# A change to a kernel

A Trainium2 kernel in raw Bass. Each change is traced through the code before it is run; then its result is given, and at the end why.

## The inputs

From the reference program:

~~~python
D_MODEL = 1024
BATCH = 1
SEQ = 1024
DEPTH = 1
DEC_BATCH = 1
DEC_SEQ = 64
PAST_LEN = 512
CHUNK = 64
D_MIX = D_MODEL
RW_WIDTH = D_MIX // 2
RW_HD = 64
RW_HEADS = RW_WIDTH // RW_HD
RW_W_RANK = 64
RW_A_RANK = 64
RW_G_RANK = 128
RW_COLS = 3 * RW_WIDTH + RW_W_RANK + RW_A_RANK + RW_G_RANK
RW_GN_EPS = 64e-5
DA_WIDTH = D_MIX - RW_WIDTH
DA_HEADS = 4
DA_HD = 64
DA_VD = 2 * DA_HD
DA_COLS = 3 * DA_WIDTH
DA_SCALE = 1.0 / math.sqrt(DA_HD)
ROT_DIM = DA_HD // 4
ROPE_THETA = 500000.0
Q_BLOCK = 128
IN_COLS = RW_COLS + DA_COLS
PEER_HEADS = 8
PEER_NKEYS = 128
PEER_N = PEER_NKEYS * PEER_NKEYS
PEER_DK = 256
PEER_HALF = PEER_DK // 2
PEER_TOPK = 16
PEER_BLOCK = 128
LN_EPS = 1e-5
ALPHA = (2.0 * DEPTH) ** 0.25
BETA = (8.0 * DEPTH) ** -0.25
kernel_name = 'hymba_rwkv7_diffattn_peer_stream_step'
~~~

The reference program's inputs, by name, type and shape:

~~~text
x_prompt: float32 [1, 1024, 1024]
x_sample: float32 [1, 64, 1024]
cache_k: float32 [1, 1, 512, 4, 128]
cache_v: float32 [1, 1, 512, 4, 128]
state_wkv: float32 [1, 1, 8, 64, 64]
state_shift: float32 [1, 1, 1, 1792]
ln_in_g: float32 [1024]
ln_in_b: float32 [1024]
w_in: float32 [1, 1024, 3328]
shift_mu: float32 [1, 1792]
rw_w0: float32 [1, 512]
rw_w2: float32 [1, 64, 512]
rw_a0: float32 [1, 512]
rw_a2: float32 [1, 64, 512]
rw_g2: float32 [1, 128, 512]
rw_kk: float32 [1, 512]
rw_ka: float32 [1, 512]
rw_rk: float32 [1, 8, 64]
rw_lnx_g: float32 [1, 512]
rw_lnx_b: float32 [1, 512]
da_lq1: float32 [1, 64]
da_lk1: float32 [1, 64]
da_lq2: float32 [1, 64]
da_lk2: float32 [1, 64]
da_subln_g: float32 [1, 128]
w_out: float32 [1, 1024, 1024]
ln1_g: float32 [1, 1024]
ln1_b: float32 [1, 1024]
peer_wq: float32 [1, 1024, 2048]
peer_subkeys: float32 [1, 8, 2, 128, 128]
peer_u: float32 [1, 16384, 1024]
peer_v: float32 [1, 16384, 1024]
ln2_g: float32 [1, 1024]
ln2_b: float32 [1, 1024]
~~~

## The kernel

This version passes the check below. Parts that the changes do not touch are left out, as marked.

~~~python
from contextlib import ExitStack
import math
import numpy as np
import concourse.bass as bass
from concourse import mybir
F32 = mybir.dt.float32
I32 = mybir.dt.int32
BF16 = mybir.dt.bfloat16
U32 = mybir.dt.uint32
ALU = mybir.AluOpType
ACT = mybir.ActivationFunctionType
AX = mybir.AxisListType
P = 128
D = 1024
KT = D // P
SEQ, DEC, PAST = 1024, 64, 512
CH = 64
HD = 64
RW = 512
NJ = RW // P
RW_COLS = 1792
DA = 512
ROT = 16
THETA = 500000.0
# ... lines 25 to 31 left out
SEG = 256
NCH = SEG // CH
NT = SEG // P
PIECE = 4
U_ROWS = 8
V_ROWS = 11
BESIDE = 20
QUAD = 32
EIGHTH = 8
MU, W0, A0, KKW, KAW, RKW, LXG, LXB, SHIFT, SUBG, LNG, LNB = 0, 14, 18, 22, 26, 30, 34, 38, 42, 56, 57, 65
NPAR = 73
# ... lines 43 to 48 left out
        self.n, self.sample, self.start, self.width = n, sample, start, width
        self.rows = min(width, P)
        self.tiles = (width + P - 1) // P
        self.chunks = width // CH
        self.last = sample or start + width == SEQ
# ... lines 54 to 59 left out
def main_steps(s):
    steps = [("embed", s, 0)]
# ... lines 62 to 126 left out
def cuts(kind, s, j):
# ... lines 128 to 135 left out
    if kind == "attn":
        steps = [("qkv", 4 / s.tiles, 0.5 / s.tiles)] * s.tiles + [("rope", 1, 1.5)]
# ... lines 138 to 176 left out
def ring_homes():
# ... lines 178 to 180 left out
    last, homes = [None] * (V_ROWS + U_ROWS), []
# ... lines 182 to 185 left out
        last[place] = n
# ... lines 187 to 203 left out
class Tally:
    def __init__(self, eng, own):
        self.eng, self.own, self.seen, self.made = eng, own, {}, 0
    def next(self, sem, n=1):
        self.seen[sem.name] = self.seen.get(sem.name, 0) + n
        self.eng.wait_ge(sem, self.seen[sem.name])
# ... lines 210 to 213 left out
    def link(self, ins):
        self.made += 1
        ins.then_inc(self.own, 1)
        self.eng.wait_ge(self.own, self.made)
    def told(self, ins, sem):
        ins.then_inc(sem, 1)
        self.next(sem)
def build(nc, ins, outs):
# ... lines 222 to 224 left out
    with ctx:
# ... lines 226 to 232 left out
        def part(*shape):
# ... lines 234 to 239 left out
        ident = part(P)
        eye2 = part(HD)
        ones2 = part(P)
        mean2 = part(P)
# ... lines 244 to 249 left out
        par = part(NPAR)
# ... lines 251 to 253 left out
        eps_gn = sb("eps_gn", [P, 1])
# ... lines 255 to 263 left out
        hT = sb("hT", [P, KT, SEG])
        mixT = sb("mixT", [P, KT, SEG])
        wts = sb("wts", [P, 2, KT, 3 * P])
        wl_al = sb("wl_al", [P, SEG])
        gate_in = sb("gate_in", [P, SEG])
        prev = sb("prev", [P, 2, 14])
        state = sb("state", [P, 2, NJ, HD])
        idx = sb("idx", [P, 2, NT, SLOTS], I32)
        gates = sb("gates", [P, 2, NT, SLOTS])
        idx_t = sb("idx_t", [P, 2, NT, P], I32)
# ... lines 274 to 276 left out
        dots = sb("dots", [P, SLOTS])
        wgt = sb("wgt", [P, SLOTS])
        wgt_t = sb("wgt_t", [P, P])
        spread_w = sb("spread_w", [P, 2, P // QUAD, EIGHTH, QUAD])
# ... lines 281 to 287 stand in the diff
            n = int(np.prod(shape))
            a = arena[:, top[0]:top[0] + n]
            top[0] += n
            assert top[0] <= ARENA, top[0]
            if len(shape) == 1:
                return a
            names = "abcd"[:len(shape)]
            kw = {c: v for c, v in zip(names[1:], shape[1:])}
            return a.rearrange(f"p ({' '.join(names)}) -> p {' '.join(names)}", **kw)
        top[0] = 3000 + NT * D
# ... lines 298 to 303 left out
        raw2 = carve(2, SEG + 1)
        dif = carve(SEG)
        top[0] = 3000
        x_in = carve(NT, D)
        top[0] = 0
        raw = carve(3, SEG + 1)
        delta = carve(SEG)
        lw = carve(SEG)
        cum = carve(SEG)
        a_t = carve(SEG)
        dec_n = carve(SEG)
        kk = carve(SEG)
        early_end = top[0] = max(top[0], 5 * SEG + 2 * NCH * CH + 3 * NCH * CH + SEG)
# ... lines 317 to 321 left out
        yraw = carve(SEG)
        assert top[0] <= early_end
        top[0] = early_end
        rkv = carve(3, SEG)
        g_t = carve(SEG)
        dec_i = carve(NCH, CH + 1)
# ... lines 328 to 333 stand in the diff
        bonus = carve(SEG)
        lt_ab = carve(NCH, 2, CH)
        mk_ak = carve(NCH, 2, CH)
        xt = carve(NCH, CH)
        p1s, us, s_out = (rkk[:, i * HD:(i + 1) * HD] for i in range(3))
        keysT = carve(SEQ)
        vals = carve(KT, P)
        qT = carve(SEG)
        qk = carve(NT, 2 * P)
        o_sq = carve(P)
        probs = carve(2, SEQ)
        by_cos, by_sin = (probs[:, 0, 512 * i:512 * i + NT * 4 * ROT].rearrange("p (g d) -> p g d", d=ROT) for i in range(2))
# ... lines 346 to 350 left out
        ss = carve(NT)
        rms = carve(NT)
# ... lines 353 to 356 left out
        qsT = carve(2, SEG)
# ... lines 358 to 360 left out
        scores = carve(NT, 2 * PH, NK)
        v16 = carve(NT, 2 * PH, TOPK)
# ... lines 363 to 366 left out
        t16 = carve(NT, PH, TOPK)
# ... lines 368 to 375 left out
        i16 = carve(NT, 2 * PH, TOPK).bitcast(U32)
        pos = carve(NT, PH, TOPK).bitcast(U32)
        posb = carve(4, PH * TOPK).bitcast(U32)
        skT = carve(2 * PH, NK)
        idx_f = carve(NT, SLOTS)
        top[0] = 9600
        lam_work = carve(HD)
        lam_in = carve(4, HD)
        pm = ctx.enter_context(nc.psum_tensor("pm", [P, 6, 512], F32))
        pacc = ctx.enter_context(nc.psum_tensor("pacc", [P, 2, 512], F32))
# ... lines 386 to 392 stand in the diff
            oT_full oT_read rms_ready h1_twin wset m_read q_full q_read qs_full qs_read idx_ready
            shift_full shift_read shift_stored idx_turned folded idx_t_ready u_used v_summed gelu_done
            weight_ready weight_turned spread_ready f_read mv2s sd2s y_ready y_stored lnm_in
            max_exp exp_ready topk_done""".split()
        S = {n: sem(n) for n in names}
# ... lines 398 to 400 left out
        PER_SEG_MAIN = 2 + NJ
        def enter(eng, me, kind, s, j):
            place = {"embed": 0, "rwkv": 1 + j, "attn": 1, "project": 1 + NJ}[kind]
            attn = NJ * s.n + {"embed": 0, "rwkv": 0, "attn": j, "project": NJ}[kind]
# ... lines 405 to 409 left out
        def leave(eng, me, chain="main"):
            eng.drain().then_inc(S[("abar_" if chain == "attn" else "bar_") + me], 1)
# ... lines 412 to 438 left out
        def sl(s, t):
            return slice(t * P, t * P + s.rows)
        def cols(s, c):
            return slice(c * CH, c * CH + CH)
        def halves():
            return (slice(0, HD), slice(HD, P))
        def x_rows(s, t):
            src = ins["x_sample"] if s.sample else ins["x_prompt"]
            return src[0, s.start + t * P:s.start + t * P + s.rows, :]
        RAW = ((1, 0), (2, 2), (0, 1))
        def column(k, x):
            return wts[:, k % 2, :, x * P:(x + 1) * P]
# ... lines 451 to 456 left out
        SETS = []
# ... lines 458 to 462 left out
        HOME = {x: i for i, x in enumerate(SETS[:2 * NJ + 1 + 9])}
        def set_number(kind, s, j, i=0):
            return s.n * (2 * NJ + 1) + 9 * pass_number(s, i if kind in ("out", "q") else 0) + HOME[kind, j]
        def weights_in(k):
            return 16 * (k // 2 + 1)
        @block.sync
        def _(sp):
            tl = Tally(sp, None)
            loaded = [0]
            def load_set(k):
                if k < len(SETS):
                    n = set_width(*SETS[k])
                    src = ins["sets"][HOME[SETS[k]], :, 0:KT * n].rearrange("p (k n) -> p k n", n=n)
                    sp.dma_start(wts[:, k % 2, :, 0:n], src).then_inc(S[f"w{k % 2}"], 16)
# ... lines 477 to 484 left out
            for kind, s, j in sp_steps:
                out_k, out_v = (k_s, v_s) if s.sample else (k_p, v_p)
                if kind == "embed":
# ... lines 488 to 490 left out
                    for t in range(s.tiles):
                        sp.dma_start(x_in[0:s.rows, t, :], x_rows(s, t)).then_inc(S[f"x_in{t}"], 16)
                        if t == 0:
                            if s.n == 0:
                                sp.dma_start(block_in[:, :], ins["block"]).then_inc(S["const_in"], 16)
                                sp.dma_start(lam_in[:, :, :], ins["lams"].rearrange("p (a b) -> p a b", b=HD)).then_inc(S["const_in"], 16)
                    if s.n == 0:
# ... lines 498 to 503 left out
                        sp.dma_start(state[:, 1, :, :], ins["state"].rearrange("p (j v) -> p j v", j=NJ)).then_inc(S["late_in"], 16)
# ... lines 505 to 522 left out
                elif kind == "attn":
# ... lines 524 to 539 left out
                    if not s.sample:
                        sp.dma_start(kt_d[j, :, s.past:s.past + s.width], keysT[:, s.past:s.past + s.width]).then_inc(S["kt_stored"], 16)
# ... lines 542 to 623 left out
        def _(act):
# ... lines 625 to 629 left out
            def spread_block(g, b):
# ... lines 631 to 636 left out
                src = wgt_t[:, 0:quads * QUAD].rearrange("p (a b) -> p a b", b=QUAD)[:, :, b * EIGHTH:(b + 1) * EIGHTH]
                act.activation(diagonal(n % 2, quads, b), src, ACT.Copy).then_inc(S["spread_ready"], 1)
# ... lines 639 to 645 left out
            def extra(kind, g):
# ... lines 647 to 652 left out
                elif kind == "close":
# ... lines 654 to 656 left out
                    if g > 0:
                        rows = TILES[g - 1][0].rows
                        tl.next(S["mv2s"])
                        act.activation(sd2[0:rows, :], mv2[0:rows, 1:2], ACT.Sqrt, bias=eps_ln[0:rows, :]).then_inc(S["sd2s"], 1)
# ... lines 661 to 671 left out
            def mixing(steps):
                for kind, s, j in steps:
                    if kind == "embed":
                        enter(act, "act", kind, s, j)
                        for t in range(s.tiles):
                            tl.next(S["mv"])
                            act.activation(sd1[0:s.rows], mv1[0:s.rows, 1:2], ACT.Sqrt, bias=eps_ln[0:s.rows, :]).then_inc(S["sd"], 1)
                            for i in range(2):
# ... lines 680 to 682 left out
                                for k in range(4 * i, 4 * i + 4):
                                    x = act.activation(hT[:, k, sl(s, t)], pm[:, i, k % 4 * P:k % 4 * P + s.rows], ACT.Identity,
                                                       bias=par[:, LNB + k:LNB + k + 1], scale=par[:, LNG + k:LNG + k + 1])
                                x.then_inc(S["t_read"], 1)
                            yield "tile"
                        if s.n == 0:
                            act.wait_ge(S["const_in"], 32)
                            act.activation(prev[:, 1, :], par[:, SHIFT:SHIFT + 14], ACT.Copy)
# ... lines 691 to 695 left out
                        for x in range(2):
                            copy_row(raw2[:, x, :], pm[:, 2 + x, 0:s.width], s, 12 + x, "lora_full").then_inc(S["lora_read"], 1)
                        yield "lora"
                        tl.next(S["lora_mixed"])
                        act.activation(wl_al[0:64, 0:s.width], wl_al[0:64, 0:s.width], ACT.Tanh)
                        act.activation(gate_in[:, 0:s.width], gate_in[:, 0:s.width], ACT.Sigmoid)
                        leave(act, "act")
                        yield "end"
                    elif kind == "rwkv":
                        w = s.width
                        for x, bank in RAW:
                            copy_row(raw[:, x, :], pm[:, bank, 0:w], s, 4 * x + j, "raw_full").then_inc(S["raw_read"], 1)
                        enter(act, "act", kind, s, j)
                        tl.next(S["lo_full"])
                        act.activation(lw[:, 0:w], pm[:, 0, 0:w], ACT.Sigmoid, bias=par[:, W0 + j:W0 + j + 1]).then_inc(S["lo_sig"], 1)
                        tl.next(S["lo_full"])
                        act.activation(a_t[:, 0:w], pm[:, 2, 0:w], ACT.Sigmoid, bias=par[:, A0 + j:A0 + j + 1]).then_inc(S["lo_sig"], 1)
                        tl.next(S["lo_full"])
                        act.activation(g_t[:, 0:w], pm[:, 1, 0:w], ACT.Copy).then_inc(S["lo_sig"], 1)
# ... lines 715 to 721 stand in the diff
                        yield "decay"
                        yield "grams"
                        tl.next(S["tok_full"])
                        act.activation(tok[:, 0:2, 0:s.chunks, :],
                                       pm[:, 1, :].rearrange("p (x c n) -> p x c n", x=2, c=NCH)[:, :, 0:s.chunks, :],
                                       ACT.Copy).then_inc(S["tok_read"], 1)
                        tl.next(S["tok_full"])
                        act.activation(tok[:, 2, 0:s.chunks, :], pm[:, 2, 0:w].rearrange("p (c n) -> p c n", n=CH),
                                       ACT.Copy).then_inc(S["tok_read"], 1)
                    elif kind == "levels":
                        for l in range(1, 6):
                            tl.next(S["z_full"])
                            act.activation(zs[:, 0:s.chunks, :], pm[:, 1, 0:s.width].rearrange("p (c n) -> p c n", n=CH),
                                           ACT.Copy).then_inc(S["z_read"], 1)
                            if l < 5:
                                tl.next(S["xm_full"])
                                act.activation(xm[:, 0:s.chunks, :], pm[:, 2, 0:s.width].rearrange("p (c n) -> p c n", n=CH),
                                               ACT.Copy).then_inc(S["x_ready"], 1)
                            tl.next(S["xz_full"])
                            act.activation(xt[:, 0:s.chunks, :], pm[:, 0, 0:s.width].rearrange("p (c n) -> p c n", n=CH),
                                           ACT.Copy).then_inc(S["xt_ready"], 1)
                            yield "level"
                    elif kind == "chunks":
                        w = s.width
                        st = state[:, 1 if s.sample else 0, j, :]
                        for c in range(s.chunks):
                            tl.next(S["p1_full"])
                            act.activation(p1s, pm[:, 0, 0:HD], ACT.Copy).then_inc(S["p1_read"], 1)
                            yield "p1"
                            tl.next(S["u_full"])
                            act.activation(us, pm[:, 1, 0:HD], ACT.Copy).then_inc(S["u_read"], 1)
                            yield "u"
                            tl.next(S["s_full"])
                            act.activation(st, pm[:, 2, 0:HD], ACT.Copy, scale=dec_i[:, c, CH:CH + 1]).then_inc(S["st_new"], 1)
                            if c == s.chunks - 1:
                                tl.next(S["y_full"])
                                act.activation(yraw[:, 0:w], pm[:, 0, SEG:SEG + w], ACT.Copy).then_inc(S["y_read"], 1)
# ... lines 759 to 765 stand in the diff
                        leave(act, "act")
                        yield "variance"
                        yield "end"
                    elif kind == "attn":
# ... lines 770 to 776 left out
                        for t in range(s.tiles):
                            tl.next(S["qkT_full"])
                            bank = 5 - 2 * t
                            act.activation(qT[:, sl(s, t)], pm[:, bank, 0:s.rows], ACT.Copy, scale=DA_SCALE).then_inc(S["qkT_read"], 1)
                            act.activation(keysT[:, s.past + t * P:s.past + t * P + s.rows], pm[:, bank, P:P + s.rows],
                                           ACT.Copy).then_inc(S["qkT_read"], 1)
                        yield "rope"
                        for t in range(s.tiles):
                            r, nk = s.rows, s.past + t * P + s.rows
                            for which in maps(s, t):
                                yield "scores"
                                tl.next(S["max_ready"])
                                for c in which:
                                    x = act.activation(probs[0:r, c, 0:nk], score_map(s, t, c), ACT.Exp, bias=negm[0:r, c:c + 1],
# ... lines 791 to 794 left out
                            for b in range((nb + 3) // 4):
                                bank = 5 - 2 * b
# ... lines 797 to 811 left out
                        act.activation(rms[0:r, 0:s.tiles], ss[0:r, 0:s.tiles], ACT.Sqrt, bias=eps_ln[0:r, :], scale=1.0 / P).then_inc(S["rms_ready"], 1)
                        yield "scale"
                        tl.next(S["oT_full"])
                        act.activation(mixT[:, NJ + j, 0:s.width], pm[:, 4, P:P + s.width], ACT.Copy, scale=sub_scale[:, :]).then_inc(S["oT_read"], 1)
# ... lines 816 to 823 left out
                    elif kind == "norm":
                        for t in s.passes[j]:
                            tl.next(S["mv"])
                            act.activation(sd3[0:s.rows], mv3[0:s.rows, 1:2], ACT.Sqrt, bias=eps_ln[0:s.rows, :]).then_inc(S["sd"], 1)
# ... lines 828 to 853 left out
                    elif kind == "topk":
# ... lines 855 to 864 left out
                        if j == s.tiles - 1:
                            leave(act, "act")
            interleave({c: mixing(STEPS[c]) for c in STEPS}, u_part, v_part, extra)
        @block.tensor
        def _(pe):
# ... lines 870 to 873 left out
            def dense(out, lhs, rhs, more=False):
                for k in range(KT):
                    x = pe.matmul(out, lhs(k), rhs(k), start=(k == 0), stop=(k == KT - 1 and not more))
                return x
            def transpose_tile(s, t, src, bank, later):
                for i in range(2):
                    if later:
                        tl.next(S["t_read"])
                    for k in range(4):
                        x = pe.transpose(pm[:, bank + i, k * P:k * P + s.rows], src[0:s.rows, (4 * i + k) * P:(4 * i + k + 1) * P],
                                         ident[0:s.rows, 0:s.rows])
                    x.then_inc(S["t_full"], 1)
            def per_head(bank, col, width, lhs, rhs, start=True, stop=True):
# ... lines 887 to 892 stand in the diff
            def u_part(g, q, part):
                pass
            def v_part(g, q, c):
                n = pieces_before(g) + q
# ... lines 897 to 900 left out
                for k in range(PIECE):
# ... lines 902 to 907 left out
                    x = pe.matmul(pacc[out, c, :], spread_w[:, blocks % 2, quad, place % EIGHTH, :], row[:, c * 512:(c + 1) * 512],
                                  start=(place == 0), stop=(place == QUAD - 1), skip_group_check=True)
                    if c == 1:
                        x.then_inc(S["v_summed"], 1)
            def extra(kind, g):
                if kind == "open" and g > 0:
# ... lines 914 to 916 left out
                    pe.wait_ge(S["weight_ready"], g)
                    if folds(g - 1) == 1:
                        x = pe.transpose(pacc[:, 0, 0:rows], wgt[0:rows, :], ident[0:rows, 0:rows])
                    else:
                        for h in halves():
                            x = pe.matmul(pacc[h, 0, 0:rows], wgt[h, 0:u_slots(g - 1)], ident[h, h], start=True, stop=True, skip_group_check=True)
                    x.then_inc(S["weight_turned"], 1)
            def raw_row(s, j, x, bank):
                k = set_number("rwkv", s, j)
                pe.wait_ge(S[f"w{k % 2}"], weights_in(k))
                dense(pm[:, bank, 0:s.width], lambda n: column(k, x)[:, n, :], lambda n: hT[:, n, 0:s.width]).then_inc(S["raw_full"], 1)
            def mixing(steps):
                for kind, s, j in steps:
                    if kind == "embed":
                        enter(pe, "pe", kind, s, j)
                        k0 = set_number("embed", s, 0)
                        for t in range(s.tiles):
                            tl.next(S["h_ready"])
                            transpose_tile(s, t, x_in[:, t, :], 0, t > 0)
                            yield "tile"
                        if s.n > 0:
                            old = SEGMENTS[s.n - 1]
                            for t in range(old.tiles):
                                pe.wait_ge(S["idx_ready"], old.first_tile + t + 1)
                                x = pe.transpose(pm[:, 5, t * P:t * P + old.rows], idx_f[0:old.rows, t, :], ident[0:old.rows, 0:old.rows])
                            x.then_inc(S["idx_turned"], old.tiles)
                        tl.next(S["t_read"], 2)
                        pe.wait_ge(S[f"w{k0 % 2}"], weights_in(k0))
                        for x in range(2):
                            dense(pm[:, 2 + x, 0:s.width], lambda k: column(k0, x)[:, k, :], lambda k: hT[:, k, 0:s.width]
                                  ).then_inc(S["lora_full"], 1)
                        leave(pe, "pe")
                        yield "lora"
                        yield "end"
                    elif kind == "rwkv":
                        w = s.width
                        if j == 0:
# ... lines 954 to 956 left out
                            for x, bank in RAW:
                                raw_row(s, j, x, bank)
                        enter(pe, "pe", kind, s, j)
                        c = slice(j * P, (j + 1) * P)
                        for bank, m, x in ((0, lora_wa[0:64, c], wl_al[0:64, 0:w]), (2, lora_wa[64:128, c], wl_al[64:128, 0:w]),
                                           (1, lora_g[:, c], gate_in[:, 0:w])):
                            tl.next(S["raw_read"])
                            pe.matmul(pm[:, bank, 0:w], m, x, start=True, stop=True).then_inc(S["lo_full"], 1)
# ... lines 965 to 975 stand in the diff
                        for c in range(s.chunks):
                            x = per_head(2, c * P, P, kt[:, cols(s, c)], kr[:, c].rearrange("p a t -> p (a t)"))
                        x.then_inc(S["g_full"], 1)
                        for c in range(s.chunks):
                            per_head(0, c * CH, CH, kr[:, c, 0, :], bt[:, cols(s, c)])
                        pe.matmul(pm[:, 0, SEG:SEG + w], ones2[:, :], rkk[:, 0:w], start=True, stop=True).then_inc(S["g_full"], 1)
                        yield "grams"
                        tl.next(S["g_read"])
                        for n, src in enumerate((kt, bt)):
                            for c in range(s.chunks):
                                for h in halves():
                                    x = pe.matmul(pm[h, 1, n * SEG + c * CH:n * SEG + (c + 1) * CH], src[h, cols(s, c)], ident[h, h],
                                                  start=True, stop=True, skip_group_check=True)
                        x.then_inc(S["tok_full"], 1)
                        tl.next(S["g_read"])
                        for c in range(s.chunks):
                            for h in halves():
                                x = pe.matmul(pm[h, 2, cols(s, c)], rkv[h, 2, cols(s, c)], ident[h, h],
                                              start=True, stop=True, skip_group_check=True)
                        x.then_inc(S["tok_full"], 1)
                        tl.next(S["join_ready"])
                        tl.next(S["tok_read"], 2)
                    elif kind == "levels":
                        for l in range(1, 6):
# ... lines 1000 to 1003 left out
                            x.then_inc(S["z_full"], 1)
# ... lines 1005 to 1017 left out
                    elif kind == "chunks":
                        st = state[:, 1 if s.sample else 0, j, :]
                        tl.next(S["xt_ready"])
                        for c in range(s.chunks):
# ... lines 1022 to 1024 left out
                            per_head(0, 0, HD, mk_ak[:, c, 0, :], tok[:, 2, c, :], False, True).then_inc(S["p1_full"], 1)
                            yield "p1"
                            tl.next(S["p1_read"])
                            per_head(1, 0, HD, xt[:, c, :], p1s).then_inc(S["u_full"], 1)
                            pe.matmul(pm[:, 2, 0:HD], ident[:, :], st, start=True, stop=False, skip_group_check=True)
                            per_head(2, 0, HD, tok[:, 0, c, :], tok[:, 2, c, :], False, False)
                            per_head(0, SEG + c * CH, CH, st, kr[:, c, 1, :], True, False)
                            per_head(0, SEG + c * CH, CH, tok[:, 2, c, :], mk_ak[:, c, 1, :], False, False)
                            yield "u"
                            tl.next(S["u_read"])
                            per_head(2, 0, HD, tok[:, 1, c, :], us, False, True).then_inc(S["s_full"], 1)
                            x = per_head(0, SEG + c * CH, CH, us, lt_ab[:, c, 1, :], False, True)
# ... lines 1037 to 1040 left out
                        w = s.width
                        tl.next(S["y_read"])
                        pe.matmul(pm[:, 2, 0:w], mean2[:, :], yraw[:, 0:w], start=True, stop=True).then_inc(S["mean_full"], 1)
                        if s.last:
                            for h in halves():
                                x = pe.matmul(pm[h, 0, 0:HD], st[h], ident[h, h], start=True, stop=True)
                            x.then_inc(S["out_full"], 1)
                        elif j + 1 < NJ:
# ... lines 1049 to 1065 stand in the diff
                    elif kind == "attn":
                        enter(pe, "pe", kind, s, j)
                        k0 = set_number("attn", s, j)
                        pe.wait_ge(S[f"w{k0 % 2}"], weights_in(k0))
                        for t in range(s.tiles):
                            dense(pm[0:s.rows, 3 + t, 0:3 * P], lambda k: hT[:, k, sl(s, t)],
                                  lambda k: wts[:, k0 % 2, k, :]).then_inc(S["qkv_full"], 1)
                            yield "qkv"
                        for t in range(s.tiles):
                            tl.next(S["roped"])
                            for n in range(2):
                                x = pe.transpose(pm[:, 5 - 2 * t, n * P:n * P + s.rows], qk[0:s.rows, t, n * P:(n + 1) * P],
                                                 ident[0:s.rows, 0:s.rows])
# ... lines 1079 to 1083 left out
                        for t in range(s.tiles):
# ... lines 1085 to 1087 left out
                            for which in maps(s, t):
                                if which == (1,):
                                    tl.next(S["half_ready"])
                                for c in which:
                                    hc = halves()[c]
                                    for n in range(0, nk, 512):
                                        m = min(512, nk - n)
                                        bank = 3 + (c if len(which) > 1 else n // 512)
# ... lines 1096 to 1122 left out
                    elif kind == "project":
                        if j == 0:
                            enter(pe, "pe", kind, s, j)
                        for i in range(3):
                            k0 = set_number("out", s, i, j)
                            pe.wait_ge(S[f"w{k0 % 2}"], weights_in(k0))
# ... lines 1129 to 1142 left out
                    elif kind == "query":
                        def query(c):
                            k0 = set_number("q", s, c // 3, j)
                            if c % 3 == 0:
                                pe.wait_ge(S[f"w{k0 % 2}"], weights_in(k0))
                            dense(pm[:, c % 2, own], lambda k: column(k0, c % 3)[:, k, :], lambda k: hT[:, k, own]).then_inc(S["q_full"], 1)
# ... lines 1149 to 1165 left out
                        if s.last:
                            pe.transpose(pm[0:14, 4, 0:P], prev[:, 1 if s.sample else 0, :], ident[:, :]).then_inc(S["shift_full"], 1)
                    elif kind == "topk":
# ... lines 1169 to 1171 left out
                        if s.sample:
# ... lines 1173 to 1175 left out
                            for f, h in enumerate(halves()):
                                pe.matmul(pm[h, 4, 0:n], ident[0:s.rows, 0:s.rows], idx_f[0:s.rows, j, f * n:(f + 1) * n], start=True, stop=True,
                                          skip_group_check=True)
# ... lines 1179 to 1187 left out
        def _(v):
# ... lines 1189 to 1210 left out
            def layer_norm(x, stats, mv, sd, r, gain, said, dev, ready, src=None, landed=False):
                src = x if src is None else src
# ... lines 1213 to 1241 left out
            def extra(kind, g):
# ... lines 1243 to 1246 left out
                elif kind == "close":
# ... lines 1248 to 1252 left out
                    if g < len(TILES):
# ... lines 1254 to 1258 left out
                        v.tensor_tensor(wgt[:, 0:n], dots[:, 0:n], gates[:, seg.n % 2, t, 0:n], ALU.mult).then_inc(S["weight_ready"], 1)
# ... lines 1260 to 1262 left out
            def mixing(steps):
                for kind, s, j in steps:
                    if kind == "embed":
# ... lines 1266 to 1275 left out
                        for x, dst in enumerate((wl_al, gate_in)):
                            tl.next(S["lora_read"])
                            shift(dst[:, 0:s.width], raw2[:, x, :], s.width, par[:, MU + 12 + x:MU + 13 + x], dif)
                        v.drain().then_inc(S["lora_mixed"], 1)
                        leave(v, "dve")
                        yield "end"
                    elif kind == "rwkv":
                        enter(v, "dve", kind, s, j)
                        w = s.width
# ... lines 1285 to 1290 left out
                        for x, bank in RAW:
                            tl.next(S["raw_read"])
                            c = 4 * x + j
                            shift(rkv[:, x, 0:w], raw[:, x, :], w, par[:, MU + c:MU + c + 1], delta)
                            if x == 1:
# ... lines 1296 to 1301 stand in the diff
                        tl.next(S["lo_sig"], 2)
                        tl.link(v.tensor_scalar(delta[:, 0:w], a_t[:, 0:w], par[:, KAW + j:KAW + j + 1], one_minus_ka[:, j:j + 1], ALU.mult, ALU.add))
# ... lines 1304 to 1313 stand in the diff
                        tl.link(v.tensor_tensor(kr[:, 0:s.chunks, 1, :], chunked(R), dec_i[:, 0:s.chunks, 1:CH + 1], ALU.mult))
                        tl.link(v.tensor_tensor(kt[:, 0:w], K, dec_n[:, 0:w], ALU.mult))
                        tl.told(v.tensor_tensor(bt[:, 0:w], sq[:, 0:w], dec_n[:, 0:w], ALU.mult), S["kr_ready"])
                        n = s.chunks
                        def gram(bank, width):
                            return pm[:, bank, 0:n * width].rearrange("p (c t) -> p c t", t=width)
                        mask = causal[:, :, :].rearrange("p a t -> p (a t)")[:, None, :].to_broadcast([P, n, P])
                        yield "grams"
                        tl.next(S["g_full"])
                        tl.told(v.tensor_tensor(lt_ab[:, 0:n].rearrange("p c a t -> p c (a t)"), gram(1, P), mask, ALU.mult), S["g_read"])
                        tl.next(S["g_full"])
                        tl.told(v.tensor_tensor(mk_ak[:, 0:n].rearrange("p c a t -> p c (a t)"), gram(2, P), mask, ALU.mult), S["g_read"])
                        tl.next(S["g_full"])
                        eye = eye2[:, None, :].to_broadcast([P, n, CH])
                        tl.link(v.tensor_tensor(xm[:, 0:n, :], gram(0, CH), first_lo[:, None, :].to_broadcast([P, n, CH]), ALU.mult))
                        tl.link(v.tensor_tensor(xm[:, 0:n, :], xm[:, 0:n, :], eye, ALU.add))
                        tl.link(v.tensor_tensor(xt[:, 0:n, :], lt_ab[:, 0:n, 0, :], lower[:, 0, None, :].to_broadcast([P, n, CH]), ALU.mult))
                        tl.told(v.tensor_tensor(xt[:, 0:n, :], xt[:, 0:n, :], eye, ALU.add), S["x_first"])
                        tl.told(v.tensor_tensor(joins[:, :, 0:n, :], lt_ab[:, None, 0:n, 0, :].to_broadcast([P, 5, n, CH]),
                                                lower[:, 1:6, None, :].to_broadcast([P, 5, n, CH]), ALU.mult), S["join_ready"])
                        tl.told(v.tensor_tensor(bonus[:, 0:w], pm[:, 0, SEG:SEG + w], V, ALU.mult), S["bon_read"])
# ... lines 1335 to 1337 left out
                    elif kind == "chunks":
                        w = s.width
# ... lines 1340 to 1342 left out
                            yield "state"
                        yield "mean"
                        tl.next(S["mean_full"])
                        tl.link(v.tensor_tensor(yraw[:, 0:w], yraw[:, 0:w], pm[:, 2, 0:w], ALU.subtract))
# ... lines 1347 to 1354 stand in the diff
                        yield "end"
                    elif kind == "attn":
                        enter(v, "dve", kind, s, j)
                        for t in range(s.tiles):
                            yield "qkv"
                        r = s.rows
                        for t in range(s.tiles):
                            tl.next(S["qkv_read"])
                            x = qk[0:r, t, :].rearrange("p (g d) -> p g d", d=HD)[:, :, 0:ROT].rearrange("p g (a d) -> p g a d", a=2)
                            for i, out in enumerate((by_cos, by_sin)):
                                factor = rope[0:r, s.first_tile + t, None, None, 8 * i:8 * i + 8].to_broadcast([r, 4, 2, 8])
                                tl.link(v.tensor_tensor(out[0:r, 4 * t:4 * t + 4, :].rearrange("p g (a d) -> p g a d", a=2), x, factor, ALU.mult))
                        x, g = qk[0:r, 0:s.tiles, :].rearrange("p t (g d) -> p (t g) d", d=HD), slice(0, 4 * s.tiles)
# ... lines 1368 to 1482 left out
def rope_tables():
    half = ROT // 2
    pos = np.concatenate([np.arange(SEQ), PAST + np.arange(DEC)]).astype(np.float32)
    inv = np.power(np.float32(THETA), -np.arange(half, dtype=np.float32) * np.float32(2.0 / ROT)).astype(np.float32)
# ... lines 1487 to 1519 left out
def kernel(**inputs):
# ... lines 1521 to 1524 left out
    for name in _INS:
        arrays[f"in_{name}"] = np.ascontiguousarray(inputs[name])
        ins[name] = nc.dram_tensor(f"in_{name}", arrays[f"in_{name}"].shape, F32, kind="ExternalInput").ap()
# ... lines 1528 to 1534 left out
    for name, x in laid.items():
        arrays[f"in_{name}"] = np.ascontiguousarray(x, dtype=np.float32)
        ins[name] = nc.dram_tensor(f"in_{name}", arrays[f"in_{name}"].shape, F32, kind="ExternalInput").ap()
# ... lines 1538 to 1541 left out
~~~

## The check

Each version is built for the chip and then run in the instruction-level simulator with its race detector on. The run must end, and the outputs must be finite and agree with the reference within bounds. A version can fail by a data race, a semaphore race, a deadlock, NaN or inf, wrong values, a read of memory that it has not written, or a refusal by the build. The simulator fills memory that was never written with NaN and refuses most reads of bytes that still belong to an earlier tile. The race detector takes semaphore waits and drains, with what follows from them, as order. Queue order serves between TensorE's matmuls and transposes, except in the row-tile case below; on another engine it does not order a compute instruction's write after an earlier compute instruction's read, whatever the distance. It also counts as data races, when nothing orders them, two engines on one PSUM bank and 32-partition quadrant, reads included; two matmuls from different row tiles of one tiling mode into one bank and quadrant; and two Pool instructions in which different Q7 cores both read or both write the same 16 partitions, the cores being counted from each operand's start partition. A wait on an engine's compute instruction covers its earlier compute instructions. Most reads of SBUF or PSUM bytes last written under another tensor's name are refused, padding included.

## Change 1, to the kernel above

~~~diff
--- before.py
+++ after.py
@@ -281,7 +281,7 @@
         st2 = sb("st2", [P, 2, 6])
         mv2 = sb("mv2", [P, 2])
         sd2 = sb("sd2", [P, 1])
-        ARENA = 12560
+        ARENA = 12568
         arena = sb("arena", [P, ARENA])
         top = [0]
         def carve(*shape):
@@ -328,6 +328,8 @@
         sq = carve(SEG)
         nrm = carve(SEG)
         rkk = carve(SEG)
+        inv_k = carve(NT, 2)
+        inv_y = carve(NT, 2)
         kr = carve(NCH, 2, CH)
         kt = carve(SEG)
         bt = carve(SEG)
@@ -386,7 +388,7 @@
         names = """own_dve own_act own_pool own_pe bar_sp bar_act bar_pe bar_dve abar_sp abar_act abar_pe abar_dve sk_in keys_found g_read bon_read half_ready const_in late_in consts
             lam_ready lam_exp_ready x_in0 x_in1 w0 w1 mv sd h_ready t_full t_read
             lora_full lora_read lora_mixed raw_full raw_read lo_full lo_sig cum_ready exps sq_ready n2_full
-            nrm_ready kr_ready g_full masked tok_full tok_read join_ready x_ready z_full z_read
+            nrm_ready inv_k_ready inv_k_full inv_y_ready inv_y_full kr_ready g_full masked tok_full tok_read join_ready x_ready z_full z_read
             xz_full x_first xt_ready xm_full p1_full p1_read u_full u_read s_full st_new y_full y_read mean_full ysq_ready var_full
             ysd out_full out_read st_stored hist qkv_full qkv_read roped kv_stored qkT_full
             qkT_read kt_stored sc_full max_ready prob_ready att_ready attT_full attT_read o_full o_read o_ready
@@ -715,7 +717,7 @@
                         yield "raw"
                         yield "shifted"
                         tl.next(S["n2_full"])
-                        act.activation(nrm[:, 0:w], pm[:, 0, 0:w], ACT.Sqrt).then_inc(S["nrm_ready"], 1)
+                        act.activation(inv_k[0:s.rows, 0:s.tiles], pm[0:s.rows, 0, 0:2 * s.tiles], ACT.Sqrt).then_inc(S["nrm_ready"], 1)
                         tl.next(S["cum_ready"])
                         act.activation(dec_i[:, 0:s.chunks, 1:CH + 1], cum[:, 0:w].rearrange("p (c t) -> p c t", t=CH), ACT.Exp, scale=DECAY)
                         act.activation(dec_n[:, 0:w], cum[:, 0:w], ACT.Exp, scale=-DECAY).then_inc(S["exps"], 1)
@@ -759,7 +761,8 @@
                             yield "state"
                         yield "mean"
                         tl.next(S["var_full"])
-                        act.activation(nrm[:, 0:w], pm[:, 1, 0:w], ACT.Sqrt, bias=eps_gn[:, :]).then_inc(S["ysd"], 1)
+                        act.activation(inv_y[0:s.rows, 0:s.tiles], pm[0:s.rows, 1, 0:2 * s.tiles], ACT.Sqrt,
+                                       bias=eps_gn[0:s.rows, :]).then_inc(S["ysd"], 1)
                         if s.last:
                             tl.next(S["out_full"])
                             act.activation(s_out, pm[:, 0, 0:HD], ACT.Copy).then_inc(S["out_read"], 1)
@@ -887,6 +890,15 @@
                 for h in halves():
                     x = pe.matmul(pm[h, bank, col:col + width], lhs[h], rhs[h], start=start, stop=stop, skip_group_check=True)
                 return x
+            def head_sums(s, bank, src, heads):
+                for t in range(s.tiles):
+                    x = pe.matmul(pm[0:s.rows, bank, 2 * t:2 * t + 2], src[:, sl(s, t)], heads[:, 0:P:HD], start=True, stop=True, skip_group_check=True)
+                return x
+            def over_channels(s, bank, inv):
+                for t in range(s.tiles):
+                    x = pe.matmul(pm[:, bank, SEG + t * P:SEG + t * P + s.rows], inv[0:s.rows, t, :, None].to_broadcast([s.rows, 2, HD]),
+                                  ident[0:s.rows, 0:s.rows], start=True, stop=True, skip_group_check=True)
+                return x
             def keep_block(bank, w, old):
                 pe.matmul(pm[:, bank, 0:w], ident[:, :], old.rearrange("p c n -> p (c n)")[:, 0:w], start=True, stop=False,
                           skip_group_check=True)
@@ -965,11 +977,12 @@
                         yield "raw"
                         tl.next(S["sq_ready"])
                         tl.next(S["lo_sig"], 3)
-                        pe.matmul(pm[:, 0, 0:w], ones2[:, :], sq[:, 0:w], start=True, stop=True).then_inc(S["n2_full"], 1)
+                        head_sums(s, 0, sq, ones2).then_inc(S["n2_full"], 1)
                         yield "shifted"
+                        tl.next(S["inv_k_ready"])
+                        over_channels(s, 0, inv_k).then_inc(S["inv_k_full"], 1)
                         yield "decay"
                         tl.next(S["kr_ready"])
-                        tl.next(S["nrm_ready"])
                         for c in range(s.chunks):
                             x = per_head(1, c * P, P, bt[:, cols(s, c)], kr[:, c].rearrange("p a t -> p (a t)"))
                         x.then_inc(S["g_full"], 1)
@@ -1049,17 +1062,18 @@
                             raw_row(s, j + 1, *RAW[0])
                         yield "mean"
                         tl.next(S["ysq_ready"])
-                        pe.matmul(pm[:, 1, 0:w], mean2[:, :], sq[:, 0:w], start=True, stop=True).then_inc(S["var_full"], 1)
-                        leave(pe, "pe")
+                        head_sums(s, 1, sq, mean2).then_inc(S["var_full"], 1)
                         if not s.last and j + 1 < NJ:
                             raw_row(s, j + 1, *RAW[1])
                         yield "variance"
+                        tl.next(S["inv_y_ready"])
+                        over_channels(s, 1, inv_y).then_inc(S["inv_y_full"], 1)
+                        leave(pe, "pe")
                         if s.last:
                             tl.next(S["out_read"])
                             if j + 1 < NJ:
                                 raw_row(s, j + 1, *RAW[0])
                                 raw_row(s, j + 1, *RAW[1])
-                        tl.next(S["ysd"])
                         if j + 1 < NJ:
                             raw_row(s, j + 1, *RAW[2])
                         yield "end"
@@ -1296,6 +1310,10 @@
                                 tl.link(v.tensor_scalar(kk[:, 0:w], K, par[:, KKW + j:KKW + j + 1], None, ALU.mult))
                                 tl.told(v.tensor_tensor(sq[:, 0:w], kk[:, 0:w], kk[:, 0:w], ALU.mult), S["sq_ready"])
                         yield "shifted"
+                        tl.next(S["nrm_ready"])
+                        norms = inv_k[0:s.rows, 0:s.tiles]
+                        tl.link(v.tensor_scalar(norms, norms, 1e-12, None, ALU.max))
+                        tl.told(v.reciprocal(norms, norms), S["inv_k_ready"])
                         tl.next(S["lo_sig"])
                         tl.told(v.tensor_tensor_scan(cum[:, 0:w], restart[:, 0:w], lw[:, 0:w], 0.0, ALU.mult, ALU.add), S["cum_ready"])
                         tl.link(v.memset(dec_i[:, :, 0:1], 1.0))
@@ -1304,10 +1322,8 @@
                         tl.link(v.tensor_tensor(K, K, delta[:, 0:w], ALU.mult))
                         tl.link(v.scalar_tensor_tensor(rkk[:, 0:w], K, par[:, RKW + j:RKW + j + 1], R, ALU.mult, ALU.mult))
                         yield "decay"
-                        tl.next(S["nrm_ready"])
-                        tl.link(v.tensor_scalar(nrm[:, 0:w], nrm[:, 0:w], 1e-12, None, ALU.max))
-                        tl.link(v.reciprocal(nrm[:, 0:w], nrm[:, 0:w]))
-                        tl.link(v.tensor_tensor(kk[:, 0:w], kk[:, 0:w], nrm[:, 0:w], ALU.mult))
+                        tl.next(S["inv_k_full"])
+                        tl.link(v.tensor_tensor(kk[:, 0:w], kk[:, 0:w], pm[:, 0, SEG:SEG + w], ALU.mult))
                         tl.link(v.scalar_tensor_tensor(sq[:, 0:w], kk[:, 0:w], -1.0, a_t[:, 0:w], ALU.mult, ALU.mult))
                         tl.next(S["exps"])
                         tl.link(v.tensor_tensor(kr[:, 0:s.chunks, 0, :], chunked(kk[:, 0:w]), dec_i[:, 0:s.chunks, 0:CH], ALU.mult))
@@ -1347,8 +1363,11 @@
                         tl.told(v.tensor_tensor(sq[:, 0:w], yraw[:, 0:w], yraw[:, 0:w], ALU.mult), S["ysq_ready"])
                         yield "variance"
                         tl.next(S["ysd"])
-                        tl.link(v.reciprocal(nrm[:, 0:w], nrm[:, 0:w]))
-                        tl.link(v.scalar_tensor_tensor(yraw[:, 0:w], yraw[:, 0:w], par[:, LXG + j:LXG + j + 1], nrm[:, 0:w], ALU.mult, ALU.mult))
+                        spreads = inv_y[0:s.rows, 0:s.tiles]
+                        tl.told(v.reciprocal(spreads, spreads), S["inv_y_ready"])
+                        tl.next(S["inv_y_full"])
+                        tl.link(v.scalar_tensor_tensor(yraw[:, 0:w], yraw[:, 0:w], par[:, LXG + j:LXG + j + 1], pm[:, 1, SEG:SEG + w],
+                                                       ALU.mult, ALU.mult))
                         tl.link(v.scalar_tensor_tensor(yraw[:, 0:w], yraw[:, 0:w], par[:, LXB + j:LXB + j + 1], bonus[:, 0:w], ALU.add, ALU.add))
                         tl.link(v.tensor_tensor(mixT[:, j, 0:w], yraw[:, 0:w], g_t[:, 0:w], ALU.mult))
                         leave(v, "dve")
~~~

### Trace

1. The hunks in order.
 - `ARENA` 12560 to 12568; `inv_k` and `inv_y` carved, each NT*2 = 4 words.
 - Four semaphores added: `inv_k_ready`, `inv_k_full`, `inv_y_ready`, `inv_y_full`.
 - ACT: `Sqrt` now reads `pm[0:s.rows, 0, 0:2*s.tiles]` into `inv_k`, and bank 1 likewise into `inv_y`.
 - PE: `head_sums` (bank, columns 0 to 3) and `over_channels` (columns SEG onward) defined.
 - PE `rwkv`: the n2 matmul becomes `head_sums` on bank 0; `over_channels` on bank 0 after "shifted"; the `nrm_ready` wait goes.
 - PE `chunks`: `head_sums` on bank 1; `leave` moves below a new `over_channels` on bank 1; `tl.next(S["ysd"])` goes.
 - DVE `rwkv`: max and reciprocal on `inv_k`, then `kk` times bank 0 columns SEG onward.
 - DVE `chunks`: reciprocal on `inv_y`, then `yraw` times bank 1 columns SEG onward.

2. Space. Two carves of 2*2 = 4 words add 8, and 12568 - 12560 = 8, so the arena assertion holds as before. SBUF grows by 32 bytes a partition.

3. Shapes of `head_sums`. With w = 256: tiles 2, rows 128. For t = 0, lhsT is `sq[:, 0:128]`, rhs is `ones2[:, 0:128:64]`, which is [128, 2], and the output is `pm[0:128, 0, 0:2]`; t = 1 writes columns 2:4. The sample has width 64: rows 64, one tile, columns 0:2. The fill of `ones2` is left out, but the old use as a head-wise sum requires columns 0 and 64 to hold the two heads' masks. Both operands are in SBUF and the output in PSUM, as TensorE requires. Second `start=True` in one bank: it clears bits and leaves data, and each group is a single matmul, so columns 0:2 survive.

4. Shapes of `over_channels`. lhsT is `inv[0:rows, t, :, None]` broadcast to [rows, 2, 64], that is 128 columns; rhs is the identity. Output element (channel, token) equals inv[token, head of channel], at columns 256 + 128t. For t = 1 the last column is 511, inside the 2 KiB bank. The values are the wanted ones.

5. Is the `Sqrt` legal with an output of [rows, tiles, 2] and an input of [rows, 2*tiles]? Element counts agree, 4 and 4 (2 and 2 for the sample), and the order is the same. Whether the builder insists on equal ranks is not shown by the printed lines; no refusal follows from them.

6. Who writes `inv_k` before each read? ACT writes rows 0:rows and tiles 0:tiles, DVE touches exactly that slice after `nrm_ready`, and PE reads it after `inv_k_ready`. `inv_y` runs the same way through `ysd` and `inv_y_ready`. No unwritten byte is read.

7. Bank 0 in `rwkv`. PE `head_sums` follows `tl.next(S["lo_sig"], 3)`. ACT reads after `n2_full`; DVE follows `nrm_ready`; PE's `over_channels` waits `inv_k_ready`, so ACT's read of bank 0 is over. DVE reads columns 256 onward after `inv_k_full`. Could PE write bank 0 during that read? PE next does `tl.next(S["kr_ready"])`, and DVE tells `kr_ready` only after the `kk` product. The removed `nrm_ready` wait is implied by the same chain. Nothing collides here.

8. DVE's new multiply takes `kk` in SBUF and one PSUM operand; the `scalar_tensor_tensor` has `yraw` in SBUF, a [P, 1] pointer in SBUF and one PSUM tensor. One PSUM tensor input is allowed on VectorE.

9. Waiting cycles. After "shifted": ACT needs `n2_full` (PE, earlier slot), DVE needs `nrm_ready`, and PE needs `inv_k_ready`. After "variance": DVE needs `ysd`, which ACT gives after "mean", and PE needs `inv_y_ready`. PE's later `leave` needs nothing from beyond DVE's current point. No cycle appears, and each new semaphore has one incrementer and one waiter: `inv_y_full` has PE raising and DVE waiting.

10. Bank 1 in `chunks`, run for j = 0 of a segment that is not last. PE: `head_sums(s, 1, sq, mean2)`, then `raw_row(s, j + 1, *RAW[1])`, which is x = 2, bank 2; its mean was read by DVE before `ysq_ready`, so that write is ordered. Then `tl.next(S["inv_y_ready"])`: this orders ACT's read of bank 1 columns 0:4 before what follows. `over_channels` writes bank 1 columns 256:512 and raises `inv_y_full`; `leave` drains PE and increments its barrier semaphore without waiting for another engine.

11. What comes next on PE? `if j + 1 < NJ: raw_row(s, j + 1, *RAW[2])`. RAW[2] is (0, 1), so `dense` writes `pm[:, 1, 0:256]`, bank 1, all four quadrants. The wait that stood before it was `tl.next(S["ysd"])`, the end of the only reader of bank 1, ACT. The reader is now DVE: `scalar_tensor_tensor(..., pm[:, 1, SEG:SEG + w], ...)`, which starts after `inv_y_full`.

12. Does any line hold `raw_row` until that read ends? Its own wait is `pe.wait_ge(S[f"w{k % 2}"], weights_in(k))`, and the same set was already awaited for RAW[0] and RAW[1]. With `s.last`, `tl.next(S["out_read"])` comes from ACT reading bank 0, and says nothing of DVE's read. `inv_y_ready` is raised before DVE's read is issued. There is no yield between `over_channels` and the `raw_row`. DVE's `leave` comes after the read, but PE consumes it only in the next `enter`, which stands after this `raw_row`.

13. Do disjoint columns help? No: the Trainium skill's PSUM page says that TensorE writing while VectorE reads the same bank and quadrant collides even at disjoint columns. PE's first matmul of `dense` can start as soon as `over_channels` finishes, exactly when DVE's 256-column read is released. The pair is unordered for j = 0, 1, 2 of every segment.

14. Row tiles. In the sample, `over_channels` runs with K = 64 at row 0; the following bank 1 `dense` uses all 128 rows, so it is not another row tile of the same tiling mode. In `rwkv` the per-head matmuls on bank 0 come after `kr_ready`, which follows `inv_k_full`. Nothing here outranks step 13.

15. Weighing. The arithmetic and the waiting chains hold. The unread-shape question in step 5 is a small risk of refusal. The unordered pair is PE's `raw_row(..., *RAW[2])` write of bank 1 against DVE's read of `pm[:, 1, SEG:SEG + w]`; no semaphore path orders it, and it is met at the first head pair. The forecast is a race report for a PSUM bank conflict.

Verdict before the run: it fails with a data race (chance of passing: 4 in 100).

### Result

The version was refused by the build.

~~~text
AssertionError: matmul: the stationary operand (lhsT) lowers to [[12568, 128], [1, 2], [0, 64]], which must be a [K, M] pattern with exactly one free dimension (got 3 dims including the partition dim); slice or rearrange lhsT so its free dims merge (the compiler back end: "RHS AP can only have one free dimension")
  line 1200, in _: interleave({c: mixing(STEPS[c]) for c in STEPS}, u_part, v_part, extra)
  line 422, in interleave: assert next(mixing[arg[0]]) == arg[1]
  line 983, in mixing: over_channels(s, 0, inv_k).then_inc(S["inv_k_full"], 1)
  line 899, in over_channels: x = pe.matmul(pm[:, bank, SEG + t * P:SEG + t * P + s.rows], inv[0:s.rows, t, :, None].to_broadcast([s.rows, 2, HD]),
~~~

## Trying a fix

The build refuses the stationary operand of `over_channels`, called for `inv_k` on bank 0. In `[[12568, 128], [1, 2], [0, 64]]`, 12568 is the arena row and 128 the rows; the two heads step by 1, and 64 channels repeat with step 0. Steps 1 and 0 cannot merge, so two free dimensions remain. The change's `inv[0:s.rows, t, :, None].to_broadcast([s.rows, 2, HD])` sets this off, for `inv_y` too. One matmul per head, into that head's 64 partitions, leaves one free dimension and needs no expanded copy. Behind it stands the race of steps 11 to 13: `RAW[2]` rewrites bank 1 without waiting for VectorE's new read. That read must raise a semaphore which PE awaits before `raw_row`; `inv_y_ready` comes too early.

~~~diff
--- before.py
+++ after.py
@@ -389,5 +389,5 @@
             lam_ready lam_exp_ready x_in0 x_in1 w0 w1 mv sd h_ready t_full t_read
             lora_full lora_read lora_mixed raw_full raw_read lo_full lo_sig cum_ready exps sq_ready n2_full
-            nrm_ready inv_k_ready inv_k_full inv_y_ready inv_y_full kr_ready g_full masked tok_full tok_read join_ready x_ready z_full z_read
+            nrm_ready inv_k_ready inv_k_full inv_y_ready inv_y_full inv_y_read kr_ready g_full masked tok_full tok_read join_ready x_ready z_full z_read
             xz_full x_first xt_ready xm_full p1_full p1_read u_full u_read s_full st_new y_full y_read mean_full ysq_ready var_full
             ysd out_full out_read st_stored hist qkv_full qkv_read roped kv_stored qkT_full
@@ -897,6 +897,7 @@
             def over_channels(s, bank, inv):
                 for t in range(s.tiles):
-                    x = pe.matmul(pm[:, bank, SEG + t * P:SEG + t * P + s.rows], inv[0:s.rows, t, :, None].to_broadcast([s.rows, 2, HD]),
-                                  ident[0:s.rows, 0:s.rows], start=True, stop=True, skip_group_check=True)
+                    for i, h in enumerate(halves()):
+                        x = pe.matmul(pm[h, bank, SEG + t * P:SEG + t * P + s.rows], inv[0:s.rows, t, i, None].to_broadcast([s.rows, HD]),
+                                      ident[0:s.rows, 0:s.rows], start=True, stop=True, skip_group_check=True)
                 return x
             def keep_block(bank, w, old):
@@ -1075,4 +1076,5 @@
                                 raw_row(s, j + 1, *RAW[0])
                                 raw_row(s, j + 1, *RAW[1])
+                        tl.next(S["inv_y_read"])
                         if j + 1 < NJ:
                             raw_row(s, j + 1, *RAW[2])
@@ -1367,6 +1369,6 @@
                         tl.told(v.reciprocal(spreads, spreads), S["inv_y_ready"])
                         tl.next(S["inv_y_full"])
-                        tl.link(v.scalar_tensor_tensor(yraw[:, 0:w], yraw[:, 0:w], par[:, LXG + j:LXG + j + 1], pm[:, 1, SEG:SEG + w],
-                                                       ALU.mult, ALU.mult))
+                        tl.told(v.scalar_tensor_tensor(yraw[:, 0:w], yraw[:, 0:w], par[:, LXG + j:LXG + j + 1], pm[:, 1, SEG:SEG + w],
+                                                       ALU.mult, ALU.mult), S["inv_y_read"])
                         tl.link(v.scalar_tensor_tensor(yraw[:, 0:w], yraw[:, 0:w], par[:, LXB + j:LXB + j + 1], bonus[:, 0:w], ALU.add, ALU.add))
                         tl.link(v.tensor_tensor(mixT[:, j, 0:w], yraw[:, 0:w], g_t[:, 0:w], ALU.mult))
~~~

Each stationary operand becomes [rows, 64] with one step-0 dimension, and the halves receive the same values as before. The new wait orders bank 1's rewrite after VectorE's read, and it is taken for every head pair, so the counts stay equal. It adds no cycle, because VectorE needs only `inv_y_full` first. Remaining risks are a refusal of a step-0 operand, one more semaphore, and an overlap in left-out arena lines. These weigh less than the evidence for passing. Chance of passing: 80 in 100.

The patched version passed the check.

The run confirms that step-0 operands of one free dimension build and give right values, and that the patched waits end; it was not run on a chip. The patch cures the fault, and both `inv_k` and `inv_y` are mended in the one helper. It gives up one matmul per tile for both heads, and the overlap of `raw_row` with VectorE's read. No run tested the `inv_y_read` wait alone.

## Why change 1 failed

Without a DoubleRow `perf_mode`, a matmul's stationary operand must lower to exactly one free dimension, as the build's message says. Two dimensions, each with a count above 1, merge only if the outer step equals the inner step times the inner count. Before the change the head-wise sums took `ones2[:, :]` and `mean2[:, :]`, each with one free dimension.

The second rule, from the Trainium skill's PSUM page, forbids TensorE to write a bank and quadrant while VectorE reads it. Before the change VectorE read `nrm` in SBUF, and `tl.next(S["ysd"])` covered ScalarE's read of bank 1.

On a chip. The build refuses this version, so no program exists and nothing reaches a chip.

The trace in hindsight. Step 4 went wrong. It expanded the broadcast to "[rows, 2, 64], that is 128 columns" and checked only the values and that the output stays inside the bank. That the 2 and the 64 form one free dimension was assumed. Writing out their steps would have shown that they cannot merge. Step 5 asked about ranks, but only for the ScalarE `Sqrt`, which the message does not name. Step 9 was also wrong to give each new semaphore one waiter: `told` ends in `self.next(sem)`, so VectorE itself waits on `inv_k_ready` and `inv_y_ready`, as TensorE does. This makes no cycle and played no part in the refusal.

Steps 10 to 13 describe a second fault, which the printed lines support but no run showed, since the failing version never built. The patched version orders that pair with `inv_y_read`. Step 15 ranked this race first, although a refusal while building comes before any race report.

To carry over. When a change feeds a matmul a broadcast or multi-dimensional stationary operand, write out its step and count pairs and check that the free dimensions merge into one. Do this before weighing races, since a build refusal comes first.
